# Rework of the cursor-steered batch loads: which batches take that path, and which queues carry their 120-partition and 8-partition parts

A Trainium2 kernel in Tile, reviewed for correctness before it was run.

## The reference

~~~python
import numpy as np
def setup_inputs():
    batch, seq, heads, dim = 16, 512, 16, 64
    return {
        "q": np.random.randn(batch, seq, heads, dim).astype(np.float32),
        "k": np.random.randn(batch, seq, heads, dim).astype(np.float32),
        "cos": np.random.randn(seq, dim // 2).astype(np.float32),
        "sin": np.random.randn(seq, dim // 2).astype(np.float32),
    }
def reference(q: np.ndarray, k: np.ndarray, cos: np.ndarray, sin: np.ndarray) -> np.ndarray:
    batch, seq, heads, dim = q.shape
    half_dim = dim // 2
    q1, q2 = q[..., :half_dim], q[..., half_dim:]
    cos_q = cos[None, :, None, :]
    sin_q = sin[None, :, None, :]
    q_rot = np.concatenate([
        q1 * cos_q - q2 * sin_q,
        q1 * sin_q + q2 * cos_q
    ], axis=-1)
    k1, k2 = k[..., :half_dim], k[..., half_dim:]
    k_rot = np.concatenate([
        k1 * cos_q - k2 * sin_q,
        k1 * sin_q + k2 * cos_q
    ], axis=-1)
    scores = np.einsum('bshd,bthd->bsht', q_rot, k_rot)
    return scores.astype(np.float32)
import numpy as _np_drawn
_drawn = setup_inputs
def setup_inputs():
    _np_drawn.random.seed(100232850)
    return _drawn()
~~~

## The kernel before

This version passed the check below.

~~~python
from contextlib import ExitStack
import concourse.bass as bass
import concourse.tile as tile
from concourse import bass_utils, mybir
from concourse.masks import make_identity
from concourse._compat import with_exitstack
@with_exitstack
def kernel_body(
    ctx: ExitStack,
    tc: tile.TileContext,
    q: bass.AP,
    k: bass.AP,
    cos: bass.AP,
    sin: bass.AP,
    out: bass.AP,
):
    nc = tc.nc
    fp32 = mybir.dt.float32
    mult = mybir.AluOpType.mult
    add = mybir.AluOpType.add
    B, S, H, D = q.shape
    HD = D // 2
    P = 128
    C = S // P
    HP = H // 2
    NST = B * C
    G = H // C
    const_pool = ctx.enter_context(tc.tile_pool(name="const", bufs=1))
    in_pool = ctx.enter_context(tc.tile_pool(name="in", bufs=2))
    part_pool = ctx.enter_context(tc.tile_pool(name="part", bufs=1))
    kt_pool = ctx.enter_context(tc.tile_pool(name="kt", bufs=2))
    qt_pool = ctx.enter_context(tc.tile_pool(name="qt", bufs=2))
    stage_pool = ctx.enter_context(tc.tile_pool(name="stage", bufs=3))
    ps_s_pool = ctx.enter_context(tc.psum_pool(name="ps_s", bufs=3))
    ps_t_pool = ctx.enter_context(tc.psum_pool(name="ps_t", bufs=2))
    dram = {
        "q": q.rearrange("b (p c) h d -> b p c h d", c=C),
        "k": k.rearrange("b (p c) h d -> b p c h d", c=C),
    }
    o_v = out.rearrange("b (p c) h t -> b c p h t", c=C)
    ident = const_pool.tile([P, P], fp32, name="ident")
    cos_t = const_pool.tile([P, C, HD], fp32, name="cos_t")
    sin_t = const_pool.tile([P, C, HD], fp32, name="sin_t")
    ss_t = const_pool.tile([P, C, 2, HD], fp32, name="ss_t")
    ss_v = ss_t.rearrange("p c x j -> p c (x j)")
    st_first = [stage_pool.tile([P, H, S], fp32, tag="stage", name="st") for _ in range(2)]
    early = stage_pool.tile([P, 2 * C * H * D], fp32, tag="stage", name="early")
    units = {}
    used = [0]
    def load_units(which, head, heads):
        n = C * heads * D
        t = early[:, used[0] : used[0] + n].rearrange("p (c e) -> p c e", c=C)
        used[0] += n
        src = dram[which][0, :, :, head : head + heads, :]
        nc.sync.dma_start(t.rearrange("p c (h d) -> p c h d", d=D), src)
        for h in range(0, heads, G):
            units[which, (head + h) // G] = t[:, :, D * h : D * (h + G)]
    batches = {}
    RELIEVED = {("q", 6): 0, ("k", 7): 1, ("q", 11): 2, ("k", 12): 3, ("q", 15): 4}
    SLOW = 4
    scratch = const_pool.tile([P, 96], fp32, name="scratch")
    tiny = [0]
    def move_cursor(n):
        y = tiny[0]
        tiny[0] += 1
        src = bass.AP(q.tensor, 512 * y, [(512, n), (64, 2), (1, 2)])
        nc.gpsimd.dma_start(scratch[:n, 4 * y : 4 * y + 4].rearrange("p (a b) -> p a b", a=2), src)
    def load_around(which, b, t):
        n, E, F = 120, C * H * D, C * H * D // 2
        x = RELIEVED[which, b]
        d = dram[which][b]
        def halves(lo, hi):
            src = bass.AP(d.tensor, d.offset + lo * E + F, [(E, hi - lo), (-F, 2), (1, F)])
            v = t[lo:hi].rearrange("p c e -> p (c e)")
            dst = bass.AP(v.tensor, v.offset + F, [v.ap[0], (-F, 2), (1, F)])
            nc.gpsimd.dma_start(dst, src)
        if x == 0:
            nc.gpsimd.inc_swdge_sem([], [], mode="reset_dge_cursor")
        else:
            move_cursor(16 - SLOW)
        if x % 2:
            move_cursor(8)
            halves(n, P)
        move_cursor(SLOW + 1)
        halves(0, n)
        if not x % 2:
            nc.sync.dma_start(t[n:].rearrange("p c (h d) -> p c h d", h=H), d[n:])
    def load(which, b):
        if b >= B:
            return
        t = in_pool.tile([P, C, H * D], fp32, tag=which + "_in", name=which + "_sb")
        batches[which, b] = t
        if (which, b) in RELIEVED:
            load_around(which, b, t)
        else:
            nc.sync.dma_start(t.rearrange("p c (h d) -> p c h d", h=H), dram[which][b])
    def rope(which, n):
        part = part_pool.tile([P, H * D], fp32, tag="part", name="part")
        if n < C:
            x = units[which, n]
            sv, k1, k2 = "p c (g j) -> p c g j", {"j": HD}, {"j": D}
            cs = cos_t.unsqueeze(2).to_broadcast((P, C, 2 * G, HD))
            ss = ss_v.unsqueeze(2).to_broadcast((P, C, G, D))
            pv = part.rearrange("p (c g j) -> p c g j", c=C, j=D)
            x5 = x.rearrange("p c (h x j) -> p c h x j", x=2, j=HD)
            p5 = part.rearrange("p (c h x j) -> p c h x j", c=C, x=2, j=HD)
            adds = [(x5[:, :, :, y], p5[:, :, :, 1 - y]) for y in range(2)]
        else:
            x = batches[which, n // C][:, n % C]
            sv, k1, k2 = "p (g j) -> p g j", {"j": HD}, {"j": D}
            cs = cos_t[:, n % C].unsqueeze(1).to_broadcast((P, 2 * H, HD))
            ss = ss_v[:, n % C].unsqueeze(1).to_broadcast((P, H, D))
            pv = part.rearrange(sv, **k2)
            x4 = x.rearrange("p (h x j) -> p h x j", x=2, j=HD)
            swapped = bass.AP(part.tensor, part.offset + HD, [part.ap[0], (D, H), (-HD, 2), (1, HD)])
            adds = [(x4, swapped)]
        xs, xc = x.rearrange(sv, **k2), x.rearrange(sv, **k1)
        def products():
            nc.vector.tensor_tensor(pv, xs, ss, op=mult)
            nc.vector.tensor_tensor(xc, xc, cs, op=mult)
        def sums():
            for y, z in adds:
                nc.vector.tensor_tensor(y, y, z, op=add)
        return [products, sums]
    kT = {}
    qT = {}
    def transposed(which, n, g, copy):
        bank = ps_t_pool.tile([P, 4, P], fp32, tag="ps_t", name="bank")
        for x in range(4):
            if n < C:
                src = units[which, n][:, x, P * g : P * (g + 1)]
            else:
                src = batches[which, n // C][:, n % C, P * (4 * g + x) : P * (4 * g + x + 1)]
            nc.tensor.transpose(bank[:, x, :], src, ident)
        src = bank
        if which == "q":
            if n not in qT:
                qT[n] = qt_pool.tile([P, HP, P], fp32, tag="qT", name="qT_t")
            dst = qT[n][:, 4 * g : 4 * g + 4, :]
        else:
            b = n // C
            if b not in kT:
                kT[b] = kt_pool.tile([P, HP, S], fp32, tag="kT", name="kT_t")
            if n < C:
                dst = kT[b][:, 2 * n + g].rearrange("p (t c) -> p t c", c=C)
                src = bank.rearrange("p c t -> p t c")
            else:
                dst = kT[b][:, 4 * g : 4 * g + 4, P * (n % C) : P * (n % C + 1)]
        copy(out=dst, in_=src)
    def store(i, st):
        nc.sync.dma_start(o_v[i // C, i % C], st)
    def scores(i, p, st):
        ps = ps_s_pool.tile([P, 2, S], fp32, tag="ps_s", name="ps")
        b = i // C
        if b == 0:
            c, hp = divmod(p, 2)
            lhs, rhs = qT[i][:, C * hp + c], kT[0][:, 2 * i + hp]
        else:
            lhs, rhs = qT[i][:, p], kT[b][:, p]
        for r in range(2):
            po, rh = ps[:, r, :], rhs[64 * r : 64 * r + 64, :]
            nc.tensor.matmul(
                out=po, lhsT=lhs[64 * r : 64 * r + 64, :], rhs=rh, start=True, stop=True
            )
        so, si = st[:, 2 * p : 2 * p + 2, :], ps
        if b > 0:
            so = so.rearrange("s r (t c) -> s r t c", c=C)
            si = si.rearrange("s r (c t) -> s r t c", c=C)
        nc.scalar.copy(out=so, in_=si)
        if b == 0 and p % 2 == 1:
            c = p // 2
            nc.sync.dma_start(o_v[0, c, :, G * i : G * (i + 1)], st[:, G * c : G * (c + 1)])
        elif b > 0 and p == HP - 1:
            store(i, st)
    def tr_act(which, n):
        for g in range(2):
            transposed(which, n, g, nc.scalar.copy)
    def run(ops):
        for op in ops:
            op()
    with tc.manual_schedule():
        for t, src in ((cos_t, cos), (sin_t, sin)):
            nc.scalar.dma_start(t, src.rearrange("(p c) j -> p c j", c=C))
        for head, heads in ((0, G), (G, H - G)):
            load_units("k", head, heads)
            load_units("q", head, heads)
        load("k", 1)
        load("q", 1)
        make_identity(nc, ident)
        nc.scalar.copy(out=ss_t[:, :, 0, :], in_=sin_t)
        nc.scalar.mul(ss_t[:, :, 1, :], sin_t, -1.0)
        for which in ("k", "q"):
            run(rope(which, 0))
            tr_act(which, 0)
        for i in range(C):
            st = st_first[i] if i < 2 else stage_pool.tile([P, H, S], fp32, tag="stage", name="st")
            if i < C - 1:
                dve = rope("k", i + 1) + rope("q", i + 1) + rope("k", C + i)
                nxt = [("k", i + 1), ("q", i + 1)]
            else:
                dve = rope("q", C) + rope("k", C + i) + rope("q", C + 1) + rope("k", 2 * C)
                nxt = [("q", C), ("k", C + i)]
            for p in range(HP):
                scores(i, p, st)
                if p in (0, 1) and i > 0:
                    run(dve[:1])
                    dve = dve[1:]
                    transposed("k", C + i - 1, p, nc.vector.tensor_copy)
                if p == 3 and i < 2:
                    load("kq"[i], 2)
                if p in (2, 6):
                    m = len(dve) - (4 if p == 2 else 2) - (2 if i == C - 1 else 0)
                    run(dve[:m])
                    dve = dve[m:]
                    tr_act(*nxt.pop(0))
            run(dve)
        load("k", 3)
        for i in range(C, NST):
            tr = {}
            if i + 1 < NST:
                tr[1], tr[3] = ("q", i + 1, 0), ("q", i + 1, 1)
            if i + C < NST:
                tr[5], tr[6] = ("k", i + C, 0), ("k", i + C, 1)
            dve = []
            if i + 2 < NST:
                dve += rope("q", i + 2)
            if i + 1 + C < NST:
                dve += rope("k", i + 1 + C)
            st = stage_pool.tile([P, H, S], fp32, tag="stage", name="st")
            for p in range(HP):
                scores(i, p, st)
                if p not in tr:
                    continue
                if tr[p][0] == "q":
                    run(dve[:1])
                    dve = dve[1:]
                    transposed(*tr[p], nc.vector.tensor_copy)
                else:
                    transposed(*tr[p], nc.scalar.copy)
            run(dve)
            if i % C == C - 2:
                load("q", i // C + 2)
            elif i % C == C - 1:
                load("k", i // C + 3)
_INS = ['q', 'k', 'cos', 'sin']
_OUTS = [((16, 512, 16, 512), 'float32')]
def kernel(**inputs):
    import numpy as _np
    import concourse.bacc as _bacc
    import concourse.tile as _tile
    from concourse import mybir as _mybir
    from concourse.bass_utils import run_bass_kernel_spmd as _run
    nc = _bacc.Bacc("TRN2", target_bir_lowering=False, num_devices=1)
    arrays, args = {}, []
    for name in _INS:
        a = _np.ascontiguousarray(inputs[name])
        if a.dtype.kind in "iu":
            a = a.astype(_np.int64)
        arrays[f"in_{name}_dram"] = a
        args.append(nc.dram_tensor(f"in_{name}_dram", a.shape, _mybir.dt.from_np(a.dtype), kind="ExternalInput").ap())
    for i, (shape, dtype) in enumerate(_OUTS):
        dt = _mybir.dt.from_np(_np.dtype(dtype))
        args.append(nc.dram_tensor(f"out_{i}_dram", shape, dt, kind="ExternalOutput").ap())
    with _tile.TileContext(nc) as tc:
        kernel_body(tc, *args)
    r = _run(nc, [arrays], core_ids=[0])
    got = tuple(r.results[0][f"out_{i}_dram"] for i in range(len(_OUTS)))
    return got[0]
~~~

## The change

Five of the q batch loads go through the GpSimd descriptor path, so that their bulk runs on 15 consecutive DMA engines and skips engine `SLOW = 4`. Small dummy DMAs in `move_cursor` bring the round-robin cursor to the engine after the slow one before each bulk transfer of 120 partitions. The remaining 8 partitions are loaded from the ScalarE queue, so they do not queue behind the output stores on the Sync queue. The chosen set moves from a mix of q and k batches to q batches 5, 8, 11, 13 and 15, and all five share one simple path.

~~~diff
--- before.py
+++ after.py
@@ -55,9 +55,9 @@
         nc.sync.dma_start(t.rearrange("p c (h d) -> p c h d", d=D), src)
         for h in range(0, heads, G):
             units[which, (head + h) // G] = t[:, :, D * h : D * (h + G)]
     batches = {}
-    RELIEVED = {("q", 6): 0, ("k", 7): 1, ("q", 11): 2, ("k", 12): 3, ("q", 15): 4}
+    RELIEVED = (("q", 5), ("q", 8), ("q", 11), ("q", 13), ("q", 15))
     SLOW = 4
     scratch = const_pool.tile([P, 96], fp32, name="scratch")
     tiny = [0]
     def move_cursor(n):
@@ -66,26 +66,19 @@
         src = bass.AP(q.tensor, 512 * y, [(512, n), (64, 2), (1, 2)])
         nc.gpsimd.dma_start(scratch[:n, 4 * y : 4 * y + 4].rearrange("p (a b) -> p a b", a=2), src)
     def load_around(which, b, t):
         n, E, F = 120, C * H * D, C * H * D // 2
-        x = RELIEVED[which, b]
         d = dram[which][b]
-        def halves(lo, hi):
-            src = bass.AP(d.tensor, d.offset + lo * E + F, [(E, hi - lo), (-F, 2), (1, F)])
-            v = t[lo:hi].rearrange("p c e -> p (c e)")
-            dst = bass.AP(v.tensor, v.offset + F, [v.ap[0], (-F, 2), (1, F)])
-            nc.gpsimd.dma_start(dst, src)
-        if x == 0:
+        if RELIEVED.index((which, b)) == 0:
             nc.gpsimd.inc_swdge_sem([], [], mode="reset_dge_cursor")
         else:
             move_cursor(16 - SLOW)
-        if x % 2:
-            move_cursor(8)
-            halves(n, P)
         move_cursor(SLOW + 1)
-        halves(0, n)
-        if not x % 2:
-            nc.sync.dma_start(t[n:].rearrange("p c (h d) -> p c h d", h=H), d[n:])
+        src = bass.AP(d.tensor, d.offset + F, [(E, n), (-F, 2), (1, F)])
+        v = t[:n].rearrange("p c e -> p (c e)")
+        dst = bass.AP(v.tensor, v.offset + F, [v.ap[0], (-F, 2), (1, F)])
+        nc.gpsimd.dma_start(dst, src)
+        nc.scalar.dma_start(t[n:].rearrange("p c (h d) -> p c h d", h=H), d[n:])
     def load(which, b):
         if b >= B:
             return
         t = in_pool.tile([P, C, H * D], fp32, tag=which + "_in", name=which + "_sb")
~~~

## The check

The check is the build for the chip, then a run in the instruction-level simulator with its race detector on. The run must end, and the outputs must be finite and agree with the reference within bounds. The ways it can end:

A. it passes
B. a data race: two accesses to the same memory (SBUF, PSUM or DRAM) that nothing orders, a PSUM bank conflict among them
C. a semaphore race: a wait that different increments can meet, or an increment or clear that is not ordered with a wait and can change what the wait sees
D. deadlock or hang: instructions wait on each other for ever, whether the build finds the cycle, the simulator stops, or the run times out
E. NaN or inf turns up in an output or on the way
F. wrong values: finite, but they differ from the reference by more than the check allows
G. a read of memory that was never written or still holds another tile's data, or an access out of bounds
H. the build refuses the kernel: no space, an operand or instruction that the hardware rules do not allow, or a check of the builder such as low-precision accumulation
I. the chip stops the program with an error

## The review, before the run

**Slot reuse of `q_in` (two slots).** `load("q", i // C + 2)` runs at `i % C == C - 2`, so at i = 4b+2 it loads batch b+2 into batch b's slot. The last readers of batch b are the transposes of `("q", 4b+3, 0)` and `("q", 4b+3, 1)`. They are emitted at p = 1 and p = 3 of that same iteration, before the load. The last rope on batch b, for row 4b+3, was emitted in iteration 4b+1. Every access to the old tile therefore precedes the new writes in program order, and Tile's release covers both writers. The old version already had a second writer on another queue (the Sync tail for even x), so that pattern is proven.

**Relieved tile over relieved tile.** This is new: q13 replaces q11 and q15 replaces q13. The GpSimd DMA must follow the earlier GpSimd and ScalarE DMAs, the DVE ropes and the PE transposes. The ropes read all 128 partitions and so waited for both loads, and the transposes follow the ropes. The chain is closed.

**DMA on the ACT queue in mid-stream.** This place deserves the least trust: `nc.scalar.dma_start(t[n:]...)`. Earlier ScalarE DMAs loaded only `cos` and `sin` and reused no slot. A DMA is issued by the sequencer, and in Tile's count a wait held by an earlier ACT copy is not its own. Tile tracks sequencers apart from engines and generates the waits.

For deadlock, the DMA needs transposes at p ≤ 3, while the p = 7 score copy precedes it in ACT's program. Nothing it waits for depends on a later ACT instruction. A wait for an older DMA on a shared semaphore lane also points backwards.

**Semaphores.** Sync and ScalarE DMAs share the hardware lanes, as `cos` and `sin` already did with the Sync loads. The GpSimd count falls from 18 DMAs (2+5+3+5+3) to 14 (2+3·4). Both exceed 8 software lanes, so lane reuse was exercised before. The cursor reset still runs once, ahead of every GpSimd DMA. q loads ascend, so index 0, `("q", 5)`, comes first at i = 14.

**Coverage and layout.** With E = 4096 and F = 2048, the source starts at `d.offset + F` with `[(E, 120), (-F, 2), (1, F)]`. It visits elements 2048–4095 and then 0–2047 of each row. The destination uses the same half order, so each element lands in place. Partitions 0–119 and 120–127 are disjoint and cover the tile. This equals the old `halves(0, n)`.

**k batches 7 and 12.** They fall through to the ordinary Sync load used by the other k batches from 1 on.

**Scratch.** `tiny` reaches 1 + 4·2 = 9, which uses 36 of 96 columns. Each dummy DMA has its own four columns and nothing reads them. The largest source offset is 512·8 + 11·512 + 65, well inside q.

**Cursor.** After the reset the cursor moves 0→5, and 120 partitions use k = 15, leaving it at 4. Then 12 brings it to 0 and 5 brings it to 5. A wrong cursor would cost only time, because the data does not depend on the engine.

**Python.** `(which, b) in RELIEVED` works on a tuple, `RELIEVED.index` gets a member, and the removed `x` and `halves` have no other use in `load_around`.

**Hardware rules.** The tail is a plain fp32 copy without cast or transpose, which the Trainium skill's "DMA: Bandwidth & Descriptors" allows from the ACT queue. Its shapes match the old Sync call. Descriptor counts are far below the limit.

**Untouched.** PSUM use, stage buffers, matmul flags, stores and arithmetic do not change, so numerics stay as they were.

Chances: A 91%, B 3%, C 2%, D 1.5%, E 0.3%, F 0.7%, G 0.7%, H 0.6%, I 0.2%.

Forecast: A.

## The result

The version passed the check. It also gave the right result on a Trainium2 chip.

## Why

The result is A, and the version also gave the right result on a Trainium2 chip. No try with a part left out is shown, so the reasons below come from the code.

**Reuse of a `q_in` slot.** The `q_in` tag has two slots, so batch b+2 takes the slot of batch b. `load("q", i // C + 2)` is emitted after the p loop of the trip with `i % C == C - 2`, that is i = 4b+2. The last PE reads of batch b are the transposes `("q", i + 1, 0)` and `("q", i + 1, 1)`, emitted at p = 1 and p = 3 of that trip. Its last rope was emitted one trip earlier. Both new writers, on GpSimd and on ScalarE, therefore follow every old access in program order, and Tile can make each of them wait.

**Tail load on the ACT queue.** `nc.scalar.dma_start(t[n:]...)` waits for DVE and PE work and for earlier loads. No ACT compute instruction touches a `q_in` tile: `nc.scalar.copy` reads PSUM banks in `scores` and `transposed`. The DMA therefore needs no completion from an ACT compute instruction on this tile. All that it waits for stands before it in the code and needs no later ACT instruction.

The position after the p loop matters. Suppose the load stood at the top of the trip (not run). In ACT's order the DMA would then precede the score copies of that trip. It would wait for the transpose at p = 3, which on PE follows the score matmuls of p = 3. Those take the third next `ps_s` slot after p = 0, hence the slot of p = 0, which the ACT copy of p = 0 frees. That copy would stand behind the DMA, and the cycle would close. The Sync queue carries no compute, so the same slip there would not close this cycle.

**Coverage.** The bulk covers `t[:n]` and the tail covers `t[n:]` with `d[n:]`, so n = 120 splits 128 rows without gap or overlap. Source and destination both start at +F and step `(-F, 2)`, so both visit elements 2048 to 4095 and then 0 to 2047 of each row. On one side only, the sign or the offset alone wrong would leave the row, and both wrong together would swap the halves (not run). Without the tail, 8 partitions would have no data of the new batch (not run).

**The two halves of the choice.** `RELIEVED` is now a tuple; `in` selects and `index` decides the reset. The q loads ascend, so `("q", 5)` at i = 14 comes first and the reset precedes every GpSimd DMA. The k batches 7 and 12 fall back to the plain Sync load.

**Scratch.** Nine dummy DMAs use 36 of 96 columns, each its own four, and nothing reads them.

**Not settled.** No time is shown, so whether the bulk really avoids engine 4, or whether this helps, is open. The count 0→5→4→0→5 follows the skill's rule for k, which also names an exception for some SWDGE copies. The data would be the same with any engine. The semaphore lanes that Tile assigned are not shown either.

## On a chip

A simulator pass alone does not show the real timing of DMAs from three queues. Here the chip result was right as well, but nothing shown tells which DMA engines carried the bulk or how long it took.

## The review in hindsight

The forecast was right. The deciding step was the slot count: "Every access to the old tile therefore precedes the new writes in program order". It rests on the trip numbers 4b+1, 4b+2 and the transposes at p = 1 and p = 3, and the code bears each of them out. The half order, the 120/8 split, the 36 scratch columns and, under the rule for k, the cursor sums are also correct. The largest source offset of the dummy DMAs is 9281, at y = 7 with 12 rows, and not the sum the review gave, which pairs y = 8 with 12 rows; both lie inside q.

The weakest closure was at the place the review trusted least. On waits borrowed from ACT it said "Tile tracks sequencers apart from engines and generates the waits", which leans on the framework. The kernel's code gives no other reason: the ACT score copy of p = 7 waits for PE matmuls that follow the transposes of p = 3, so its wait would cover the DMA's need on PE if engine and sequencer were counted as one. The waits that Tile emitted are not shown.

The deadlock argument was sound, but it did not say what a load at the top of the trip would change. "Descriptor counts are far below the limit" came without a number; the tail has only 8 rows, each contiguous in DRAM.

## What to carry to other kernels

When a load moves to the queue of an engine that also computes, list what the DMA must wait for and check that none of it needs a later instruction of that same engine, counting PSUM slots as well as tiles. When one tile is filled by two queues, check that the parts cover it exactly, that both wait for every read and write of the old tile in that slot, and that the readers wait for both. Steering which DMA engine carries a transfer does not change the bytes, so a passing check says nothing of whether the steering works.
